# A change to a kernel

A Trainium2 kernel in Tile. Each change is traced through the code before it is run; then its result is given, and at the end why.

## The inputs

From the reference program:

~~~python
D_MODEL = 1024
BATCH = 1
SEQ = 1024
DEPTH = 1
MIX_WIDTH = D_MODEL
HG_WIDTH = MIX_WIDTH // 2
HG_HEAD_DIM = 128
HG_HEADS = HG_WIDTH // HG_HEAD_DIM
GL_WIDTH = MIX_WIDTH - HG_WIDTH
GL_HEADS = 4
GL_DV = GL_WIDTH // GL_HEADS
GL_DK = GL_DV // 2
GL_QK = GL_HEADS * GL_DK
GATE_RANK = 16
GATE_TAU = 16.0
CHUNK = 16
N_GROUPS = 8
EXPERTS_PER_GROUP = 8
N_EXPERTS = N_GROUPS * EXPERTS_PER_GROUP
TOP_K = 2
D_EXPERT = D_MODEL // 2
MOE_BLOCK = 128
DEEPNORM_ALPHA = (2.0 * DEPTH) ** 0.25
DEEPNORM_BETA = (8.0 * DEPTH) ** -0.25
LN_EPS = 1e-5
IN_SPLITS = (HG_WIDTH, HG_WIDTH, HG_WIDTH, HG_WIDTH, GL_QK, GL_QK, GL_WIDTH, GATE_RANK, GL_WIDTH)
IN_COLS = sum(IN_SPLITS)
kernel_name = 'hymba_hgrn2_gla_hmoe_deepnorm'
_drawn_inputs = setup_inputs
def setup_inputs(seed: int = 0) -> dict:
    key = jax.random.key(seed)
    ks = jax.random.split(key, 20)
    L = DEPTH
    f32 = jnp.float32
    def nrm(k, shape, scale):
        return jax.random.normal(k, shape, f32) * scale
    col_scale = jnp.concatenate([jnp.full((n,), DEEPNORM_BETA if i in (2, 6) else 1.0, f32)
                                 for i, n in enumerate(IN_SPLITS)])
    return {
        'x': nrm(ks[0], (BATCH, SEQ, D_MODEL), 1.0),
        'w_in': nrm(ks[1], (L, D_MODEL, IN_COLS), D_MODEL ** -0.5) * col_scale,
        'w_a2': nrm(ks[2], (L, GATE_RANK, GL_QK), GATE_RANK ** -0.5),
        'b_a': nrm(ks[3], (L, GL_QK), 0.1),
        'lb_logits': nrm(ks[4], (L + 1, HG_WIDTH), 0.5),
        'norm_h': 1.0 + nrm(ks[5], (L, HG_WIDTH), 0.02),
        'norm_g': 1.0 + nrm(ks[6], (L, GL_WIDTH), 0.02),
        'w_out': nrm(ks[7], (L, MIX_WIDTH, D_MODEL), MIX_WIDTH ** -0.5 * DEEPNORM_BETA),
        'ln1_g': 1.0 + nrm(ks[8], (L, D_MODEL), 0.02),
        'ln1_b': nrm(ks[9], (L, D_MODEL), 0.02),
        'w_group_router': nrm(ks[10], (L, D_MODEL, N_GROUPS), D_MODEL ** -0.5),
        'w_expert_router': nrm(ks[11], (L, D_MODEL, N_EXPERTS), D_MODEL ** -0.5),
        'w_gate': nrm(ks[12], (L, N_EXPERTS, D_MODEL, D_EXPERT), D_MODEL ** -0.5 * DEEPNORM_BETA),
        'w_up': nrm(ks[13], (L, N_EXPERTS, D_MODEL, D_EXPERT), D_MODEL ** -0.5 * DEEPNORM_BETA),
        'w_down': nrm(ks[14], (L, N_EXPERTS, D_EXPERT, D_MODEL), D_EXPERT ** -0.5 * DEEPNORM_BETA),
        'ln2_g': 1.0 + nrm(ks[15], (L, D_MODEL), 0.02),
        'ln2_b': nrm(ks[16], (L, D_MODEL), 0.02),
    }
def setup_inputs(seed=0):
    import zlib
    import numpy as np
    out = dict(_drawn_inputs(seed))
    spreads = {}
    factors = {'w_a2': 2.684,
     'b_a': 6.441,
     'norm_h': 8.0,
     'norm_g': 8.0,
     'ln1_g': 2.947,
     'ln1_b': 2.803,
     'ln2_g': 2.863,
     'ln2_b': 2.858}
    for name, (base, spread) in spreads.items():
        noise = np.random.default_rng([zlib.crc32(name.encode()), seed]).standard_normal(out[name].shape)
        drawn = base * np.exp(spread * noise) if base else spread * noise
        out[name] = __import__('jax').numpy.asarray(drawn.astype(out[name].dtype))
    for name, factor in factors.items():
        out[name] = (out[name] * factor).astype(out[name].dtype)
    return out
~~~

## The kernel

This version passes the check below. Parts that the changes do not touch are left out, as marked.

~~~python
from contextlib import ExitStack
import numpy as np
import concourse.bass as bass
import concourse.tile as tile
from concourse import mybir
from concourse._compat import with_exitstack
F32 = mybir.dt.float32
F32R = mybir.dt.float32r
BF = mybir.dt.bfloat16
I32 = mybir.dt.int32
AF = mybir.ActivationFunctionType
OP = mybir.AluOpType
AX = mybir.AxisListType
PSUM = bass.MemoryType.PSUM
T = 1024
D = 1024
NT = T // 128
KT = D // 128
NH = 8
NE = 64
FF = 512
CAP = 64
OVB = 128
NOV = 80
ALPHA = 2.0 ** 0.25
EPS = 1e-5
BIG = 4096.0
# ... lines 28 to 46 left out
def mixer_moe_kernel(ctx: ExitStack, tc: tile.TileContext, x_in, xT_in, wf_in, wv_in, wvg_in, wa2_in,
# ... lines 48 to 50 left out
    V, S, G, PE = nc.vector, nc.scalar, nc.gpsimd, nc.tensor
    cpool = ctx.enter_context(tc.tile_pool(name="consts", bufs=1))
    voap = ctx.enter_context(tc.tile_pool(name="voa", bufs=1))
    dram = ctx.enter_context(tc.tile_pool(name="dram", bufs=1, space=bass.MemoryType.DRAM))
    cst = cpool.tile([128, C_MSK], F32, name="cst")
    cols = cpool.tile([128, 66], F32, name="cols")
    ident = cst[:, C_ID:C_ID + 128]
    VOA = voap.tile([128, NT, NH, 128], F32, name="VOA")
    x1d = dram.tile([T, D], F32, name="x1d")
    yd = dram.tile([2 * T, D], F32, name="yd")
    lb = cpool.tile([128, 4], F32, name="lb")
    oml = cpool.tile([128, 4], F32, name="oml")
    def rstd_of(pool, var, n, nm):
        pad = dict(padded_shape=[128, 2 * NT])
        ve = pool.tile([128, n], F32, name=nm + "ve", **pad)
        V.tensor_scalar(ve, var, EPS, None, op0=OP.add)
        y = pool.tile([128, n], F32, name=nm + "y", **pad)
        t = pool.tile([128, n], F32, name=nm + "t", **pad)
        V.tensor_scalar(t.bitcast(I32), ve.bitcast(I32), 1, None, op0=OP.logical_shift_right)
# ... lines 70 to 75 left out
    def after(a, b, reason, kind=mybir.DependencyClass.Sync):
        tc.add_manual_dep(a.ins, b.ins.name, mybir.DependencyInfo(kind, mybir.DependencyReason.DATA), reason=reason)
    def order(a, b, reason):
        after(a, b, reason, mybir.DependencyClass.NoSync)
    xpool = tc.alloc_tile_pool(name="xT", bufs=1, side="right")
    xh = xpool.tile([128, KT, T], F32R, name="xh")
    xl = xpool.tile([128, KT, T], F32R, name="xl")
    psA = ExitStack()
    ps_tr = psA.enter_context(tc.tile_pool(name="ps_tr", bufs=3, space=PSUM))
    ps_ou = psA.enter_context(tc.tile_pool(name="ps_ou", bufs=3, space=PSUM))
    ps_proj = psA.enter_context(tc.tile_pool(name="ps_proj", bufs=2, space=PSUM))
    ps_sc = ps_tr
    gl = ExitStack()
    mc = gl.enter_context(tc.tile_pool(name="mixc", bufs=1))
    pers = gl.enter_context(tc.tile_pool(name="pers", bufs=1))
    g1 = gl.enter_context(tc.tile_pool(name="gla1", bufs=1))
    g2 = gl.enter_context(tc.tile_pool(name="gla2", bufs=2))
    small = gl.enter_context(tc.tile_pool(name="small", bufs=2))
    wst = tc.alloc_tile_pool(name="wst", bufs=2, side="right")
    wa2 = mc.tile([128, 256], F32, name="wa2")
    gaT = mc.tile([128, 256], F32, name="gaT")
    gahl = mc.tile([128, KT, 32], F32R, name="gahl")
    msk0 = mc.tile([128, 32], F32, name="msk0")
    mski = mc.tile([128, 160], I32, name="mski")
    zt = g2.tile([128, 512], F32, name="vt", bufs=2)[:, 0:256].bitcast(BF)
    V.memset(zt, 0.0)
    S.activation(zt[:, 0:1], zt[:, 0:1], AF.Sigmoid)
    zp = ps_tr.tile([128, 512], F32, name="trp")
    Kb = [pers.tile([128, T], F32, name=f"Kb{i}") for i in range(2)]
    Qb = [pers.tile([128, T], F32, name=f"Qb{i}") for i in range(2)]
    Ab = [pers.tile([128, NT, 128], F32, name=f"Ab{i}") for i in range(2)]
    Sg = [pers.tile([128, 256], F32, name=f"Sg{i}") for i in range(2)]
    ones = pers.tile([128, 128], F32, name="ones")
    queue, wts, late = [], {}, []
    done, count, cur, limit = [0], [0], [None], [0]
    def weights(i, parts=2):
# ... lines 112 to 114 left out
        hi = wst.tile([128, KT, 128], F32R, name="wh")
        lo = wst.tile([128, KT, 128], F32R, name="wl")
        m = KT // parts
        wts[i] = hi, lo
        for j in range(parts):
            ks = slice(j * m, j * m + m)
            raw = wst.tile([128, m, 128], F32, name="wr", bufs=1)
# ... lines 122 to 124 left out
    def block(i):
# ... lines 126 to 128 left out
        for n in range(2):
            ps = ps_proj.tile([128, 512], F32, name="pp")[:hi.shape[-1]]
# ... lines 131 to 139 left out
    def step():
# ... lines 141 to 153 left out
        return True
    def fill(n):
        end = count[0] + n
        while count[0] < end and step():
            pass
    def need(i):
        while done[0] <= i and step():
            pass
        while late:
            late.pop(0)[1]()
    def to_rows(h):
        def evac(ps, ts):
            vt = g2.tile([128, 512], F32, name="vt", bufs=2)
            S.copy(vt, ps)
            def turn():
                tp = ps_tr.tile([128, 4, 128], F32, name="trp")
                for i in range(4):
                    PE.transpose(tp[:, i], vt[:, i * 128:(i + 1) * 128], ident)
                V.tensor_copy(VOA[:, ts.start // 128:ts.stop // 128, h], tp)
            late.append((count[0] + 28, turn))
        return evac
    def gated(h):
        def evac(ps, ts):
            S.activation(ps, ps, AF.Silu)
            o = VOA[:, ts.start // 128:ts.stop // 128, h]
            V.tensor_tensor(o, o, ps.rearrange("p (a b) -> p a b", b=128), OP.mult)
        return evac
    def low_rank(ps, ts):
        for g in range(2):
            r = ts.start // 8 + 32 * g
            S.copy(gaT[r:r + 32], ps[:, g * 256:g * 256 + 256])
    kq = {}
    def k_tile(u):
        kq[u] = [g2.tile([128, T], F32, name=n) for n in ("k", "q")]
    def k_of(u):
        def evac(ps, ts):
            if ts.start == 0:
                k_tile(u)
            if u < 4:
                S.activation(kq[u][0][:, ts], ps, AF.Sigmoid)
            else:
                S.copy(kq[u][0][:, ts], ps)
        return evac
    def q_of(u):
        return lambda ps, ts: S.mul(kq[u][1][:, ts], ps, 128.0 ** -0.5 if u < 4 else 64.0 ** -0.5)
    at = {}
    def put(name, src, evac):
        at[name] = len(queue)
        queue.append((src, evac))
    def put_kq(u):
        f = 2 * u
        put(f"k{u}", wf_in[f], k_of(u))
        put(f"q{u}", wf_in[f + 1], q_of(u))
    def put_v(h):
        put(f"v{h}", (wv_in[h // 2] if h < 6 else wvg_in)[:, :, 128 * (h % 2):128 * (h % 2) + 128], to_rows(h))
    def put_gate(h):
        put(f"g{h}", wf_in[12 + h], gated(h))
# ... lines 211 to 225 left out
    def first_blocks():
        homes = ((g2, "osb"), (g2, "d"), (g2, "osb"), (g2, "d"), (g1, "KLt"), (g1, "QI"), (g2, "k"), (g2, "q"))
        xr = [pool.tile([128, KT, 128], F32, name=name) for pool, name in homes]
        raw = [g1.tile([128, KT, 128], F32, name=n) for n in ("lg", "P")]
        for i in range(2):
            wts[i] = [wst.tile([128, KT, 128], F32R, name=n) for n in ("wh", "wl")]
        def ks(i, parts=2):
            return slice(i * KT // parts, (i + 1) * KT // parts)
        def load_x(E, q, i, parts=2):
            E.dma_start(xr[q][:, ks(i, parts)], xT_in[q][:, ks(i, parts)])
        def load_w(E, w, i):
            E.dma_start(raw[w][:, ks(i)], queue[w][0][:, ks(i)])
        def split_w(w, i):
            hi, lo = wts[w]
            S.copy(hi[:, ks(i)], raw[w][:, ks(i)])
            V.tensor_tensor(lo[:, ks(i)], raw[w][:, ks(i)], hi[:, ks(i)], OP.subtract)
        def upper(q, i, parts, copy):
            return copy(xh[:, ks(i, parts), q * 128:q * 128 + 128], xr[q][:, ks(i, parts)])
        def lower(q, i, parts):
            ts = slice(q * 128, q * 128 + 128)
            return V.tensor_tensor(xl[:, ks(i, parts), ts], xr[q][:, ks(i, parts)], xh[:, ks(i, parts), ts], OP.subtract)
        Y = nc.sync
        load_w(S, 0, 0)
# ... lines 249 to 270 left out
        banks = [[ps_proj.tile([128, 512], F32, name="pp") for _ in range(2)] for _ in range(2)]
        def products(n, w, k, own, cs=slice(0, 512)):
            hi, lo = wts[w]
            ts = slice(n * 512 + cs.start, n * 512 + cs.stop)
            if own:
                PE.matmul(banks[n][w][:, cs], hi[:, k], xh[:, k, ts], start=(k == 0 and cs.start == 0), stop=False)
                PE.matmul(banks[n][w][:, cs], lo[:, k], xh[:, k, ts], start=False, stop=False)
            else:
                PE.matmul(banks[n][w], hi[:, k], xl[:, k, ts], start=False, stop=(k == KT - 1))
                if k == KT - 1:
                    queue[w][1](banks[n][w], ts)
        for h in range(2):
            for k in range(KT)[ks(0)]:
                products(0, 0, k, True, slice(256 * h, 256 * h + 256))
        for own in (True, False):
            for i in range(2):
                for w in range(own and i == 0, 2):
                    for k in range(KT)[ks(i)]:
                        products(0, w, k, own)
        for w in range(2):
            for own in (True, False):
                for k in range(KT):
                    products(1, w, k, own)
        done[0] = 2
        weights(2)
    def setup():
        ac = g1.tile([128, 512], F32, name="acc")
        mskf, gar = ac[:, 0:160], ac[:, 256:384].rearrange("p (k n) -> p k n", n=16)
        nc.sync.dma_start(mskf, const_in[:, C_MSK:])
        nc.sync.dma_start(gar, wvg_in[:, :, 256:272])
        nc.sync.dma_start(wa2, wa2_in)
        sm = small.tile([128, 4], F32, name="sm", bufs=1)
        e0 = small.tile([128, 4], F32, name="e0", bufs=1)
        e1 = small.tile([128, 4], F32, name="e1", bufs=1)
# ... lines 305 to 323 left out
    def prepare(u):
        k, q = kq[u]
        lg = g1.tile([128, T], F32, name="lg")
        P = g1.tile([128, T], F32, name="P")
        ready[u] = q, k, lg, P
        if u < 4:
            V.tensor_scalar(k, k, oml[:, u:u + 1], lb[:, u:u + 1], op0=OP.mult, op1=OP.add)
            S.activation(lg, k, AF.Ln)
            yield
            V.tensor_scalar(k, k, -1.0, 1.0, op0=OP.mult, op1=OP.add)
        else:
            p = u - 4
            ba = cols[:, 8 + p:9 + p]
            e = g2.tile([128, T], F32, name="d")
            for n in range(4):
                ts = slice(n * 256, (n + 1) * 256)
                zp_ = ps_proj.tile([128, 256], F32, name="pp")
                r = slice(32 * n, 32 * n + 32)
                PE.matmul(zp_, wa2[r, p * 128:(p + 1) * 128], gaT[r], start=True, stop=True)
                S.activation(e[:, ts], zp_, AF.Abs, bias=ba)
                V.tensor_scalar(lg[:, ts], zp_, ba, 0.0, op0=OP.add, op1=OP.min)
            yield
            S.activation(e, e, AF.Exp, scale=-1.0)
            S.activation(e, e, AF.Ln, bias=1.0)
            G.tensor_tensor(lg, lg, e, OP.subtract)
        yield
        for c in range(NT):
            cs = slice(c * 128, (c + 1) * 128)
            V.tensor_tensor_scan(P[:, cs], ones, lg[:, cs], 0.0, OP.mult, OP.add)
            if c % 2:
                yield
    def gla(u, n_0, n_lv, n_ch, before, during):
        h0, nh, sc = (u, 1, 1.0) if u < 4 else (2 * u - 4, 2, 1.0 / 16.0)
        q, k, lg, P = ready.pop(u)
        dk = 128 // nh
        W = nh * 128
        rows = [slice(hh * dk, (hh + 1) * dk) for hh in range(nh)]
        Pc = P.rearrange("p (c i) -> p c i", i=128)
        A = Ab
        KLt = g1.tile([128, NT, 128], F32, name="KLt")
        acc = g1.tile([128, nh, NT, 32], F32, name="acc", padded_shape=[128, 2, NT, 32])
# ... lines 365 to 367 left out
        def second(a, li):
            return a.rearrange("p c (n two h) -> p c n two h", two=2, h=1 << li)[:, :, :, 1] if li else a
        def masked(sps, li):
            for hh in range(nh):
                if li == 0:
                    V.tensor_tensor(acc[:, hh], sps[hh], msk0[:, None, :].to_broadcast([128, NT, 32]), OP.mult)
                else:
                    m = second(mski[:, None, 32 * li:32 * li + 32], li)
                    V.copy_predicated(second(acc[:, hh], li), m.to_broadcast([128, NT, 16 >> li, 1 << li]),
                                      sps[hh].rearrange("p c (n h) -> p c n h", h=1 << li))
        def banks(shape):
            n = shape[0] * shape[1]
            return [(ps_sc.tile([128, 512], F32, name="trp") if hh == 0 else ps_ou.tile([128, 512], F32, name="ou"))
                    [:, :n].rearrange("p (c t) -> p c t", c=shape[0]) for hh in range(nh)]
        made = {}
        def level(li):
# ... lines 384 to 388 left out
            if li == 0:
                lo_ = lg.rearrange("p (b two) -> p b two", two=2)[:, :, 1]
                e = g2.tile([128, T], F32, name="d")
# ... lines 392 to 398 left out
            else:
                nb = T // (2 * h)
                e = g2.tile([128, T], F32, name="d")
# ... lines 402 to 405 left out
                kp = V.tensor_tensor(Kv[:, :, 0], kv[:, :, 0], ev[:, :, 0], OP.mult)
                if li == 1 and carried:
                    order(kp, carried[-1], "the state of the unit in front goes first")
                G.tensor_tensor(ev[:, :, 1], Pv[:, :, 1], ref, OP.subtract)
# ... lines 410 to 412 left out
        def scores(li, Kt, Qt):
            if li < 5:
                sp = banks([NT, 16 if li else 32])
                for c in range(NT):
                    for hh in range(nh):
                        for j in range(4):
                            o = c * 128 + 32 * j
                            PE.matmul(sp[hh][32 * j:32 * j + 32, c], Kt[rows[hh], o:o + 32],
                                      second(Qt[rows[hh], None, o:o + 32], li)[:, 0], start=True, stop=True)
                masked(sp, li)
                if li == 4:
                    for hh in range(nh):
                        for j in range(4):
                            d_ = slice(32 * j, 32 * j + 32)
                            (G.tensor_copy if hh == 0 else S.copy)(A[hh][d_, :, d_], acc[d_, hh])
            elif li == 5:
                sp = banks([4, 32])
                for c in range(NT):
                    for hh in range(nh):
                        for b in range(2):
                            o = c * 128 + 64 * b
                            u_ = 64 * b + 32 * (c % 2)
                            PE.matmul(sp[hh][u_:u_ + 32, c // 2], Kt[rows[hh], o:o + 32],
                                      Qt[rows[hh], o + 32:o + 64], start=True, stop=True)
                for hh in range(nh):
                    for b in range(2):
# ... lines 439 to 441 left out
            elif nh == 1:
                sp = ps_sc.tile([128, 4, 64], F32, name="trp")
                for c in range(NT):
                    o = c * 128
                    u_ = 64 * (c % 2)
                    PE.matmul(sp[u_:u_ + 64, c // 2], Kt[:, o:o + 64], Qt[:, o + 64:o + 128], start=True, stop=True)
                for e in range(2):
                    S.copy(A[0][0:64, e::2, 64:128], sp[64 * e:64 * e + 64])
            else:
                sp = banks([NT, 64])
                for c in range(NT):
                    o = c * 128
                    for hh in range(nh):
                        PE.matmul(sp[hh][rows[hh], c], Kt[rows[hh], o:o + 64], Qt[rows[hh], o + 64:o + 128], start=True,
                                  stop=True)
                for hh in range(nh):
                    S.copy(A[hh][0:64, :, 64:128], sp[hh][rows[hh]])
        QI = g1.tile([128, T], F32, name="QI")
        gdec = small.tile([128, NT], F32, name="gdec")
        dd = {}
        def decayed_q():
            S.activation(QI, P, AF.Exp, scale=sc)
            order(V.tensor_copy(gdec, QI.rearrange("p (c i) -> p c i", i=128)[:, :, 127]), made[5], "scores go first")
            order(V.tensor_tensor(QI, q, QI, OP.mult), made[5], "scores go first")
        def decayed_k():
            d = dd[0] = g1.tile([128, T], F32, name="lg")
            G.tensor_tensor(d.rearrange("p (c i) -> p c i", i=128), Pc[:, :, 127:128].to_broadcast([128, NT, 128]),
                            Pc, OP.subtract)
            S.activation(d, d, AF.Exp, scale=sc)
            order(V.tensor_tensor(d, k, d, OP.mult), made[3], "scores go first")
        def turn_k(half):
            tp = ps_tr.tile([128, 4, 128], F32, name="trp")
            for i in range(4):
                c = half * 4 + i
                PE.transpose(tp[:, i], dd[0][:, c * 128:(c + 1) * 128], ident)
            S.copy(KLt[:, half * 4:half * 4 + 4], tp)
        kqs = {0: level(0)}
        fill(n_0)
        for li in range(7):
            if li < 6:
# ... lines 482 to 493 left out
        osb = [g2.tile([128, NT, 128], F32, name="osb") for _ in range(nh)]
        ssq2 = small.tile([128, 2, NT], F32, name="ssq")[:, :nh]
# ... lines 496 to 501 left out
        def state(c, up):
# ... lines 503 to 506 left out
            for hh in range(nh):
                r = slice(hh * dk, (hh + 1) * dk)
                w = slice(hh * 128, (hh + 1) * 128)
                if c == 0:
                    V.tensor_copy(Sn[r, w], up[r])
# ... lines 512 to 514 left out
        state(0, ps_ou.tile([128, 512], F32, name="ou")[:, 256:384])
        for c in range(NT):
            cs = slice(c * 128, (c + 1) * 128)
            ou = ps_ou.tile([128, 512], F32, name="ou")
            op = ou[:, :W]
            if c:
                PE.matmul(op, QI[:, cs], states[c - 1][:, :W], start=True, stop=False)
            for hh in range(nh):
                PE.matmul(op[:, hh * 128:(hh + 1) * 128], A[hh][:, c], VOA[:, c, h0 + hh], start=(c == 0),
# ... lines 524 to 526 left out
            for hh in range(nh):
                w = slice(hh * 128, (hh + 1) * 128)
                junk = small.tile([128, 128], BF, name="junk")
                S.activation(junk, op[:, w], AF.Square, accum_out=ssq[hh][:, c:c + 1])
                V.tensor_copy(osb[hh][:, c], op[:, w])
            next(steps, None)
            fill(n_ch)
        for _ in steps:
            pass
        def norm():
            sq = ssq2.rearrange("p h c -> p (h c)")
            V.tensor_scalar(sq, sq, 1.0 / 128, None, op0=OP.mult)
            rs = rstd_of(small, sq, nh * NT, "n").rearrange("p (h c) -> p h c", h=nh)
            for hh in range(nh):
                V.tensor_tensor(osb[hh], osb[hh], rs[:, hh, :, None].to_broadcast([128, NT, 128]), OP.mult)
        turns = [norm]
        for hh in range(nh):
            def turn(half, hh=hh):
                gain = cols[:, 10 + h0 + hh:11 + h0 + hh]
                tp = ps_tr.tile([128, 4, 128], F32, name="trp")
                for i in range(4):
                    PE.transpose(tp[:, i], osb[hh][:, half * 4 + i], ident)
                V.tensor_scalar(VOA[:, half * 4:half * 4 + 4, h0 + hh], tp, gain, None, op0=OP.mult)
            turns += [lambda half=half, turn=turn: turn(half) for half in range(2)]
        return turns
    def mixer():
        limit[0] = at["g6"]
        for i in range(12):
            PE.matmul(zp, zt[:, 0:128], zt, start=True, stop=True)
        first_blocks()
        setup()
# ... lines 558 to 568 left out
    tb = ctx.enter_context(tc.tile_pool(name="tables", bufs=1, reuse_waits="tile"))
    rank = tb.tile([128, NT, 2], F32, name="rank")
    gatev = tb.tile([128, NT, 2], F32, name="gatev")
    oh12 = tb.tile([128, 2, NT, NE], BF, name="oh12")
    oh1, oh2 = oh12[:, 0], oh12[:, 1]
    msum = tb.tile([128, NE], F32, name="msum")
    trib = tb.tile([128, 128], BF, name="trib")
    oneb = tb.tile([128, 128], BF, name="oneb")
# ... lines 577 to 581 left out
    gidx = tb.tile([128, NE // 2], I32, name="gidx")
    oidx = tb.tile([128, NE // 2], I32, name="oidx")
    tokf = tb.tile([128, NE // 2], F32, name="tokf")
    gcol = tb.tile([128, NE // 2], F32, name="gcol")
    b1 = ExitStack()
    woh, wol = {}, {}
    def load_wout(k, raws, bufs=None):
        for c in range(0, D, 512):
            cs = slice(c, c + 512)
            raw = raws.tile([128, 512], F32, name="raw", bufs=bufs)
            nc.sync.dma_start(raw, wout_in[k * 128:(k + 1) * 128, cs])
            S.copy(woh[k][:, cs], raw)
            V.tensor_tensor(wol[k][:, cs], raw, woh[k][:, cs], OP.subtract)
    W1N, W2N = 4, 4
    w2p = ctx.enter_context(tc.tile_pool(name="w2", bufs=W2N, reuse_waits="tile"))
    for k in range(0, KT, 2):
        wt = w2p.tile([128, 2, 2, D], F32R, name="w2u")
        for j in range(2):
            woh[k + j], wol[k + j] = wt[:, j, 0], wt[:, j, 1]
    ohp = b1.enter_context(tc.tile_pool(name="ohp", bufs=2, reuse_waits="tile"))
    def split(t, half):
        ot = VOA[:, t, 4 * half:4 * half + 4].rearrange("p h d -> p (h d)")
        oh = ohp.tile([128, 512], F32R, name="oh")
        ol = ohp.tile([128, 512], F32R, name="ol")
        S.copy(oh, ot)
        G.tensor_tensor(ol, ot, oh, OP.subtract)
        return oh, ol
    with tc.tile_pool(name="wor", bufs=4, reuse_waits="tile") as wor:
        for k in range(4):
            load_wout(k, wor)
        early = [split(t, 0) for t in range(2)]
    fill(1000)
    psA.close()
    wst.release()
    xpool.release()
    rp = b1.enter_context(tc.tile_pool(name="rp", bufs=2, reuse_waits="tile"))
    sp2 = b1.enter_context(tc.tile_pool(name="sp2", bufs=2, reuse_waits="tile"))
    wr = rp.tile([128, KT, 72], F32, name="wr", bufs=1)
    S.dma_start(wr, wr_in)
    w1p = ctx.enter_context(tc.tile_pool(name="w1", bufs=W1N, side="right", reuse_waits="tile"))
    preR = tc.alloc_tile_pool(name="preR", bufs=1, side="right", reuse_waits="tile")
    rows = preR.tile([128, 4, 2, 512], F32, name="w3u")
# ... lines 624 to 626 left out
    for e in range(0, NE, 2):
        units += [(w_, e + (b ^ (e // 2 % 2))) for w_ in (wg_in, wu_in, wd_in) for b in range(2)]
    NU = 6 * npair
    utile = {}
    def load_unit(i):
        if i >= NU:
            return None
        src, e = units[i]
        shape = [128, 4, D] if src is wd_in else [128, KT, FF]
        if i in (4, 5, 14):
            t = (preL if i == 5 else preR).tile(shape, F32, name="w3u")
        else:
            r = (i if i < 4 else i - 2 if i < 14 else i - 3) % (W1N + W2N)
            t = (w1p if r < W1N else w2p).tile(shape, F32, name="w1u" if r < W1N else "w2u")
        sv = src[e].rearrange("(p c) n -> p c n", c=4 if src is wd_in else KT)
        utile[i] = t
        if i < NU - NSPL:
            return nc.sync.dma_start(t, sv)
        if i % 2 == 0:
            pend.append((t, sv))
            return None
        for a_, b_ in ((0, 2), (2, 3), (3, 4)) if i == NU - 1 else ((0, 2), (2, 4)) if src is wd_in else ((0, 4), (4, KT)):
            for t_, s_ in (pend[-1], (t, sv)):
                d = nc.sync.dma_start(t_[:, a_:b_], s_[:, a_:b_])
        return d
    def load_after(i):
        if i not in (5, 14):
            load_unit(i + W1N + W2N + (2 if i < 5 else 1 if i < 14 else 0))
    pend = []
    NSPL = 12
    psB = ExitStack()
    ps_h = psB.enter_context(tc.tile_pool(name="ps_h", bufs=4, space=PSUM))
    ps_xt = psB.enter_context(tc.tile_pool(name="ps_xt", bufs=2, space=PSUM))
    ps_l = psB.enter_context(tc.tile_pool(name="ps_l", bufs=1, space=PSUM))
    ps_t = psB.enter_context(tc.tile_pool(name="ps_t", bufs=1, space=PSUM))
    tabp = ps_t.tile([128, NE], F32, name="tabp")
    def router(t):
        lt = lgt.pop(t)
        el = lt[:, 8:72].rearrange("p (g e) -> p g e", g=8)
        tl = lambda n, w, d=F32: sp2.tile([128, w], d, name=n)
# ... lines 667 to 671 left out
        sel = sp2.tile([128, 8, 8], F32, name="sel")
# ... lines 673 to 677 left out
        rtop[t] = V.tensor_tensor(oh12[:, :, t], expert[:, None, :].to_broadcast([128, 2, NE]),
                                  ei[:, 0:2, None].to_broadcast([128, 2, NE]), OP.is_equal)
        m = sp2.tile([128, NE], BF, name="m", bufs=3)
        msb = sp2.tile([128, NE], BF, name="msb", bufs=3)
# ... lines 682 to 686 left out
        enc = sp2.tile([128, 2], F32, name="enc", bufs=3)
# ... lines 688 to 710 left out
    def ranks(t, E=V):
        m, msb, enc = mt.pop(t)
        R = ps_l.tile([128, NE], F32, name="lp")
        PE.matmul(R, oneb, msb, start=True, stop=False)
        PE.matmul(R, trib, m, start=False, stop=True)
        rhs = sp2.tile([128, 2, 2, 2, 32], F32, name="rhs", bufs=1)
        ov = oh12[:, :, t].rearrange("p j (a b) -> p j b a", b=2)
        wide = lambda a: a[:, :, None, None].to_broadcast([128, 2, 2, 32])
        own = t == NT - 1
        if own:
            E.tensor_tensor(rhs[:, :, :, 0], ov, wide(enc), OP.mult)
        ops = []
        for j, oh in enumerate((oh1, oh2)):
            jk = sp2.tile([128, NE], BF, name="jk")
            ops.append(V.scalar_tensor_tensor(jk, oh[:, t], 1.0, R, op0=OP.mult, op1=OP.mult,
                                              accum_out=rank[:, t, j:j + 1]))
        if not own:
            E.tensor_tensor(rhs[:, :, :, 0], ov, wide(enc), OP.mult)
        so = sp2.tile([128, 2, CAP], F32, name="so", bufs=1)
        V.tensor_tensor(so, slots[:, None, :].to_broadcast([128, 2, CAP]),
                        rank[:, t, :, None].to_broadcast([128, 2, CAP]), OP.is_equal)
        if not own:
            E.tensor_tensor(rhs[:, :, :, 1], ov, wide(gatev[:, t]), OP.mult)
        rst[t] = so, rhs
        return ops
    def table_part(k, dst):
        so, rhs = rst[NT - 1]
        for j in range(2):
            for b in range(2):
                PE.matmul(dst[64 * b:64 * b + 64], so[:, j], rhs[:, j, b, k], start=(k == 1 and j == 0), stop=(j == 1))
    def tables(t):
        so, rhs = rst.pop(t)
        for j in range(2):
            for b in range(2):
                PE.matmul(tabp[64 * b:64 * b + 64], so[:, j], rhs[:, j, b].rearrange("p k a -> p (k a)"),
                          start=(t == 0 and j == 0), stop=False)
    hpt, mt, lgt, rtop, rst = {}, {}, {}, {}, {}
    def load_res(t):
        return nc.sync.dma_start(rt[t], x_in[t * 128:(t + 1) * 128].rearrange("p (a n) -> p a n", a=2))
    def w_out(t, half, ohl, behind=None):
        oh, ol = ohl
        hpt[t] = [ps_h.tile([128, 512], F32, name="hp") for _ in range(2)]
        for n, hp in enumerate(hpt[t]):
            ns = slice(n * 512, (n + 1) * 512)
            for i in range(4):
                k = 4 * half + i
                ks = slice(i * 128, i * 128 + 128)
                PE.matmul(hp, oh[:, ks], woh[k][:, ns], start=(i == 0), stop=False)
                PE.matmul(hp, oh[:, ks], wol[k][:, ns], start=False, stop=False)
                end = PE.matmul(hp, ol[:, ks], woh[k][:, ns], start=False, stop=(i == 3))
                if behind and i == 1 - n:
                    order(end, behind, "the router of the tile before goes first")
    def first_sum(t):
        r, hp = rt[t], hpt.pop(t)
        for n in range(2):
            V.scalar_tensor_tensor(r[:, n], r[:, n], ALPHA, hp[n], op0=OP.mult, op1=OP.add)
    def norm1(t):
        r, hp = rt[t], hpt.pop(t)
        st = sp2.tile([128, 2, 6], F32, name="st")
        for n in range(2):
            V.tensor_tensor(r[:, n], r[:, n], hp[n], OP.add)
            V.bn_stats(st[:, n], r[:, n])
        first = t % 2 == 0 and t < NT - 2
        if first:
            mvs[t + 1] = sp2.tile([128, 2, 2], F32, name="mv", bufs=2)
        mv2 = mvs[t + 1] if first else mvs.pop(t) if t < NT - 2 else sp2.tile([128, 1, 2], F32, name="mv1", bufs=2)
# ... lines 777 to 781 left out
        tl = lambda name: sp2.tile([128, n], F32, name=name + str(n))
        ve, hv, g, nrs, rs, nm = [tl(n_) for n_ in ("ve", "hv", "ge", "nrs", "rs", "nm")]
        V.tensor_scalar(ve, var, EPS, None, op0=OP.add)
        V.tensor_scalar(g.bitcast(I32), ve.bitcast(I32), 1, None, op0=OP.logical_shift_right)
# ... lines 786 to 798 left out
    def scaled_rows(t):
        r = rt[t]
        rs, nm, _ = stats[t]
        for n in range(2):
            S.activation(r[:, n], r[:, n], AF.Identity, bias=nm, scale=rs)
        S.dma_start(x1d[t * 128:(t + 1) * 128].rearrange("p (a n) -> p a n", a=2), r)
    def logits(t):
        r = rt[t]
        tps = []
        for half in range(2):
            tp = ps_xt.tile([128, 4, 128], F32, name="xtp")
# ... lines 810 to 812 left out
        lp = (ps_h.tile([128, 512], F32, name="hp") if t > NT - 3 else ps_l.tile([128, 72], F32, name="lp"))[:, :72]
        for half in range(2):
            xt = rp.tile([128, 4, 128], F32, name="xt", bufs=2)
# ... lines 816 to 820 left out
        lg = sp2.tile([128, 72], F32, name="lg", bufs=3)
# ... lines 822 to 826 left out
        V.scalar_tensor_tensor(lg, lp, rs, lg, op0=OP.mult, op1=OP.add)
        lgt[t] = lg
        return end
    csb = rp.tile([128, 2, 72], F32, name="csb", bufs=1)
    xa, xb = [rp.tile([128, 4, 128], F32, name="xt", bufs=2).rearrange("p a b -> p (a b)") for _ in range(2)]
# ... lines 832 to 843 left out
    slots = sp2.tile([128, CAP], F32, name="slots", bufs=1)
# ... lines 845 to 847 left out
    expert = sp2.tile([128, NE], F32, name="expert", bufs=1)
# ... lines 849 to 852 left out
    big2 = sp2.tile([128, 2], F32, name="big2", bufs=1)
# ... lines 854 to 859 left out
    for t in range(NT):
# ... lines 861 to 871 left out
        if t == 1:
            csp = ps_l.tile([128, 2, 72], F32, name="lp")
# ... lines 874 to 880 left out
        last = t == NT - 1
# ... lines 882 to 914 left out
    noff = tb.tile([128, NE // 2], F32, name="noff")
# ... lines 916 to 922 left out
    gt = ps_l.tile([128, 72], F32, name="lp")[:, 0:32]
    table_part(1, gt)
    V.scalar_tensor_tensor(noff, noff, 1.0, tokf, op0=OP.mult, op1=OP.add)
# ... lines 926 to 931 left out
    ps_g = mp.enter_context(tc.tile_pool(name="ps_g", bufs=2, space=PSUM))
    ps_y = mp.enter_context(tc.tile_pool(name="ps_y", bufs=2, space=PSUM))
    ps_x = mp.enter_context(tc.tile_pool(name="ps_x", bufs=2, space=PSUM))
    ps_c = mp.enter_context(tc.tile_pool(name="ps_c", bufs=2, space=PSUM))
    m1 = ctx.enter_context(tc.tile_pool(name="m1", bufs=1, reuse_waits="tile"))
    for xg in xgs[:2]:
        G.memset(xg, 0.0)
    mw = ctx.enter_context(tc.tile_pool(name="mw", bufs=2, reuse_waits="tile"))
    preL = tc.alloc_tile_pool(name="preL", bufs=1, reuse_waits="tile")
    yrings = []
    def yring(side):
        yrings.append(ctx.enter_context(tc.tile_pool(name="ys" + side, bufs=2, side=side, reuse_waits="tile")))
    load_unit(8)
    def gather(dst, idx):
        return G.indirect_dma_start(out=dst, out_offset=None, in_=x1d,
                             in_offset=bass.IndirectOffsetOnAxis(ap=idx, axis=0),
                             bounds_check=T - 1, oob_is_err=False)
    def scatter(dst, idx, src, rows):
        return G.indirect_dma_start(out=dst, out_offset=bass.IndirectOffsetOnAxis(ap=idx, axis=0),
                             in_=src, in_offset=None, bounds_check=rows - 1, oob_is_err=False)
    def transposed(src, halves=(0, 1)):
        xt = xts.rearrange("p (c s) -> p c s", c=KT)
        sv = src.rearrange("p (k c) -> p c k", c=KT)
        for half in halves:
            tp = ps_x.tile([128, 4, 128], F32, name="tp")
            for i in range(4):
                PE.transpose(tp[:, i], sv[:, half * 4 + i], ident)
            for i in range(4):
                c = half * 4 + i
                S.activation(xt[:, c], tp[:, i], AF.Identity, bias=cols[:, 42 + c:43 + c], scale=cols[:, 34 + c:35 + c])
        return xt
    def product(gp, up):
        sg = mw.tile([128, FF], F32, name="sg", bufs=1)
        S.activation(sg, gp, AF.Silu)
        V.tensor_tensor(sg, sg, up, OP.mult)
        return sg
    def hidden(sg):
        hp = ps_x.tile([128, 4, 128], F32, name="tp")
        sv = sg.rearrange("p (k c) -> p c k", c=4)
        for c in range(4):
            PE.transpose(hp[:, c], sv[:, c], ident)
        hT = mw.tile([128, 4, 128], F32, name="hT", bufs=1)
        V.tensor_copy(hT, hp)
        return hT
    def scaled(yps, n, gate_col, yh, yl):
        ns = slice(n * 512, (n + 1) * 512)
        S.mul(yh[:, ns], yps[n], gate_col)
        V.scalar_tensor_tensor(yl[:, ns], yps[n], gate_col, yh[:, ns], op0=OP.mult, op1=OP.subtract)
    def norm2(o, stats_of, w, root=None):
        mv = mw.tile([128, 2], F32, name="mv")
        V.bn_aggr(mv, stats_of.rearrange("p a b -> p (a b)"))
        ve, hv, g, rs = [mw.tile([128, 1], F32, name=n_) for n_ in ("zve", "zhv", "zg", "zy")]
        V.tensor_scalar(ve, mv[:, 1:2], EPS, None, op0=OP.add)
        V.tensor_scalar(hv, mv[:, 1:2], EPS, -0.5, op0=OP.add, op1=OP.mult)
        if root:
            S.activation(g, ve, AF.Sqrt)
            for n in range(2):
                ns = slice(n * 512, (n + 1) * 512)
                V.scalar_tensor_tensor(o[:, ns], root[n], mv[:, 0:1], w[0][:, ns], op0=OP.subtract, op1=OP.mult)
            V.reciprocal(rs, g)
# ... lines 992 to 999 left out
        return V.scalar_tensor_tensor(o, o, rs, w[1], op0=OP.mult, op1=OP.add)
    over = m1.tile([128, 1], I32, name="over")
    onum = m1.tile([128, 1], I32, name="onum")
    def count_check():
        msb = mw.tile([128, NE], BF, name="omsb", bufs=1)
        V.tensor_copy(msb, msum)
        cnt = ps_x.tile([128, NE], F32, name="tp")
        PE.matmul(cnt, oneb, msb, start=True, stop=True)
        f = mw.tile([128, NE], F32, name="omax", bufs=1)
        V.tensor_scalar(f, cnt, float(CAP), None, op0=OP.is_gt)
        V.tensor_reduce(over, f, AX.X, OP.max)
    one1 = m1.tile([128, 1], F32, name="one1")
    def gained(E, o):
        first = E.tensor_tensor(o, o, ln1[0], OP.mult)
        E.tensor_tensor(o, o, ln1[1], OP.add)
        return first
    GP = 4
    def group_rows(g):
        w = mw.tile([128, GP, 128], F32, name="sg", bufs=1)
        V.tensor_tensor(w, ident[:, None, :].to_broadcast([128, GP, 128]),
                        tokf[:, GP * g:GP * g + GP, None].to_broadcast([128, GP, 128]), OP.mult)
        tp = ps_x.tile([128, GP, 128], F32, name="tp")
        PE.matmul(tp.rearrange("p a b -> p (a b)"), one1.to_broadcast([128, 128]), w.rearrange("p a b -> p (a b)"),
                  start=True, stop=True)
        trow = mw.tile([128, GP, 128], F32, name="trow", bufs=1)
        S.copy(trow, tp)
        return trow
    def masks(trow, p, end=None):
        ms = []
        for q in range(p - p % GP, end or p + 1):
            m = mw.tile([128, 128], F32R, name="same", bufs=5)
            V.tensor_scalar(m, trow[:, p % GP], tokf[:, q:q + 1], None, op0=OP.is_equal)
            ms.append((q, m))
        return ms
    def add_rows(cps, ms, part=None):
        ops = [(n, q, m, j, i) for n in range(2) for j, (q, m) in enumerate(ms) for i in range(2)]
        for n, q, m, j, i in ops[part] if part else ops:
            PE.matmul(cps[n], m, ys[q][:, i, n * 512:(n + 1) * 512], start=(not part and j == 0 and i == 0),
                      stop=(not part and j == len(ms) - 1 and i == 1))
    def finish_rows(p, cps):
        xg = xgs[p % 3]
        st = mw.tile([128, 2, 6], F32, name="st")
        if p == npair - 1:
            for n in range(2):
                V.bn_stats(st[:, n], cps[n])
            norm2(xg, st, ln2, cps)
        else:
            for n in range(2):
                ns = slice(n * 512, (n + 1) * 512)
                V.scalar_tensor_tensor(xg[:, ns], xg[:, ns], ALPHA, cps[n], op0=OP.mult, op1=OP.add)
                V.bn_stats(st[:, n], xg[:, ns])
            norm2(xg, st, ln2)
        outs.append(scatter(out, oidx[:, p:p + 1], xg, T))
        return outs[-1]
# ... lines 1054 to 1059 left out
    def pairs():
        def spread(j, pool, name):
            tp = pool.tile([128, 4, 128], F32, name=name)
            for k in range(4):
                PE.matmul(tp[:, k], cols[:, 34 + 4 * j + k:35 + 4 * j + k].to_broadcast([128, 128]), ident, start=True,
                          stop=True)
            order(V.tensor_copy(lns[j // 2].rearrange("p (q c) -> p c q", c=8)[:, 4 * (j % 2):4 * (j % 2) + 4], tp), tabs,
                  "the tables go first")
        for j, (pool, name) in enumerate(((ps_g, "gu"), (ps_g, "gu"), (ps_y, "yp"), (ps_y, "yp"), (ps_c, "cp"),
                                          (ps_c, "cp"))):
            spread(j, pool, name)
        last = npair - 1
        xt, cps, ms, trow = transposed(xgs[0]), None, None, None
        for p in range(npair):
            if p < last:
                fetch = gather(xgs[(p + 1) % 3], gidx[:, p + 1:p + 2])
            gp = ps_g.tile([128, FF], F32, name="gu")
            up = ps_g.tile([128, FF], F32, name="gu")
            cps = [ps_c.tile([128, 512], F32, name="cp") for _ in range(2)] if p else None
            if p == last:
                g_ = gained(G, xgs[p % 3])
                add_rows(cps, ms)
                sent = finish_rows(p - 1, cps)
                order(sent, g_, "the residual of the last rows is ready early")
                own = w1p.tile([128, 2, D], F32, name="w1u")
                V.tensor_scalar(own[:, 1, 0:128], trow[:, p % GP], tokf[:, p:p + 1], None, op0=OP.is_equal)
                V.tensor_scalar(own[:, 1, 128:256], ident, ALPHA, None, op0=OP.mult)
                ms, cl = masks(trow, p, p), [ps_c.tile([128, 512], F32, name="cp") for _ in range(2)]
            for u, dst in ((0, gp), (2, up)):
                for c in range(KT):
                    if p == last and u == 2 and c == KT // 2:
                        for n in range(2):
                            PE.matmul(cl[n], own[:, 1, 128:256], xgs[p % 3][:, n * 512:(n + 1) * 512], start=True,
                                      stop=False)
                    for b in range(2):
                        PE.matmul(dst[64 * b:64 * b + 64], xt[:, c, 64 * b:64 * b + 64], utile[6 * p + u + b][:, c],
                                  start=(c == 0), stop=(c == KT - 1))
                for b in range(2):
                    load_after(6 * p + u + b)
                if u == 0:
                    sg = mw.tile([128, FF], F32, name="sg", bufs=1)
                    silu = S.activation(sg, gp, AF.Silu)
                    if p == last:
                        order(S.activation(mw.tile([128, 1], F32, name="zve"), one1, AF.Sqrt), silu, "one table, then the other")
                    if 0 < p < last:
                        add_rows(cps, ms)
                        sent = finish_rows(p - 1, cps)
                        if p == last - 1:
                            dr = G.drain()
                            order(dr, sent, "the rows that are complete go first")
                            order(dr, fetch, "all gathers are behind it")
            if p < last:
                g_ = gained(G, xgs[p % 3])
            if 0 < p < last:
                order(g_, sent, "the rows that are complete go first")
            V.tensor_tensor(sg, sg, up, OP.mult)
            if p == 0:
                spread(6, ps_c, "cp")
                spread(7, ps_c, "cp")
            if p < last:
                transposed(xgs[(p + 1) % 3], (0,))
            if p == last:
                add_rows(cl, ms, slice(0, 4))
            hT = hidden(sg)
            if p == last:
                add_rows(cl, ms, slice(4, 12))
            if p % GP and p < last:
                ms = masks(trow, p)
            yps = [ps_y.tile([128, 512], F32, name="yp") for _ in range(2)]
            if p == 2:
                preR.release()
                yring("right")
            if 0 < p < last:
                ys[p] = yrings[p // 2 % 2].tile([128, 2, D], F32R, name="y")
            def down(n, c):
                for b in range(2):
                    PE.matmul(yps[n][64 * b:64 * b + 64], hT[:, c, 64 * b:64 * b + 64],
                              utile[6 * p + 4 + b][:, c, n * 512:(n + 1) * 512], start=(c == 0), stop=(c == 3))
            if p < last - 1:
                for n in range(2):
                    for c in range(4):
                        down(n, c)
                    if n == 0:
                        xt = transposed(xgs[(p + 1) % 3], (1,))
                        if p % GP == 0:
                            trow = group_rows(p // GP)
                            ms = masks(trow, p)
                    if p:
                        scaled(yps, n, gcol[:, p:p + 1], ys[p][:, 0], ys[p][:, 1])
                if p == 0:
                    preL.release()
                    yring("left")
                    ys[p] = yrings[0].tile([128, 2, D], F32R, name="y")
                    for n in range(2):
                        scaled(yps, n, gcol[:, p:p + 1], ys[p][:, 0], ys[p][:, 1])
            else:
                if p < last:
                    xt = transposed(xgs[(p + 1) % 3], (1,))
                for c in range(4):
                    for n in range(2):
                        down(n, c)
                if p < last:
                    for n in range(2):
                        scaled(yps, n, gcol[:, p:p + 1], ys[p][:, 0], ys[p][:, 1])
            for b in range(2):
                load_after(6 * p + 4 + b)
            if p == npair // 2:
                count_check()
        y = own[:, 0]
        S.mul(y[:, 0:512], yps[0], gcol[:, last:last + 1])
        V.tensor_scalar(y[:, 512:D], yps[1], gcol[:, last:last + 1], None, op0=OP.mult)
        for n in range(2):
            PE.matmul(cl[n], own[:, 1, 0:128], y[:, n * 512:(n + 1) * 512], start=False, stop=True)
        finish_rows(last, cl)
    with tc.manual_schedule(engines={mybir.EngineType.PE}):
        pairs()
    def block_tables():
        bt = w1p.tile([128, 4096], F32, name="w1u")
        at = [0]
        def t1(w):
            at[0] += w
            return bt[:, at[0] - w:at[0]]
        mg = msum[0:1].rearrange("p (g e) -> p g e", g=8)
        V.tensor_tensor(mg, mg, first_slot(1), OP.subtract)
        msb = mw.tile([128, NE], BF, name="omsb", bufs=1)
        V.tensor_copy(msb, msum)
        cnt = ps_x.tile([128, NE], F32, name="tp")
        PE.matmul(cnt, oneb, msb, start=True, stop=True)
        nb, inc, st_ = t1(NE), t1(NE), t1(NE)
        V.tensor_scalar(nb, cnt, 0.0, None, op0=OP.is_gt)
        for k in range(1, 8):
            V.scalar_tensor_tensor(nb, cnt, float(OVB * k), nb, op0=OP.is_gt, op1=OP.add)
        one = t1(NE)
# ... lines 1193 to 1205 left out
        V.tensor_scalar(odd, oexp, 1, 1, op0=OP.logical_shift_right, op1=OP.bitwise_and)
# ... lines 1207 to 1209 left out
        for j, oh in enumerate((oh1, oh2)):
            pr = mw.tile([128, NT, NE], F32, name="sg", bufs=1)
# ... lines 1212 to 1216 left out
        V.tensor_scalar(fl, rk, float(OVB), None, op0=OP.is_ge)
# ... lines 1218 to 1220 left out
        for j, oh in enumerate((oh1, oh2)):
            pr = mw.tile([128, NT, NE], F32, name="sg", bufs=1)
# ... lines 1223 to 1225 left out
        op_ = ps_x.tile([128, 2, NOV], F32, name="tp")
        for q in range(NT * 2):
            t, j = divmod(q, 2)
            so = t1(OVB)
            V.tensor_scalar(so, cst[:, C_SL128:C_SL128 + OVB], sl[:, q:q + 1], None, op0=OP.is_equal)
            rhs = bt[:, 3456:3456 + 2 * NOV].rearrange("p (a b) -> p a b", a=2)
            en = t1(1)
# ... lines 1233 to 1244 left out
    def block(i):
        ei = nc.values_load(oexp[0:1, bass.ds(i, 1)], engines=(mybir.EngineType.SP,), min_val=0, max_val=NE - 1,
                            skip_runtime_bounds_check_because="counts of compares with 63 experts' ends")
        oi = mw.tile([128, 2], I32, name="oi", bufs=1)
        oc = mw.tile([128, 1], F32, name="oc", bufs=1)
# ... lines 1250 to 1255 left out
        gp = ps_g.tile([128, FF], F32, name="gu")
        up = ps_g.tile([128, FF], F32, name="gu")
        for src, dst in ((wg_in, gp), (wu_in, up)):
            wt = w2p.tile([128, KT, FF], F32, name="w2u")
# ... lines 1260 to 1263 left out
        wt = w2p.tile([128, 4, D], F32, name="w2u")
        nc.sync.dma_start(wt, wd_in[bass.ds(ei, 1)].rearrange("e (p c) n -> p (e c) n", c=4))
        yo = xgs[1]
        for n in range(2):
            ns = slice(n * 512, (n + 1) * 512)
            yp = ps_y.tile([128, 512], F32, name="yp")
# ... lines 1270 to 1273 left out
    def block_sums():
        for t in range(NT):
# ... lines 1276 to 1283 left out
            st = mw.tile([128, 2, 6], F32, name="st")
# ... lines 1285 to 1291 left out
    with tc.For_i(0, nfl):
        ovt = w1p.tile([128, 4, NOV], F32, name="w1u")
# ... lines 1294 to 1301 left out
_INS = ("x", "xT", "wf", "wv", "wvg", "wa2", "cols", "wout", "ln", "wr", "wg", "wu", "wd", "const")
# ... lines 1303 to 1334 left out
def kernel(**inputs):
# ... lines 1336 to 1340 left out
    for name in _INS:
        a = lay[name]
        arrays[f"in_{name}_dram"] = a
        args.append(nc.dram_tensor(f"in_{name}_dram", a.shape, mybir.dt.from_np(a.dtype), kind="ExternalInput").ap())
    args.append(nc.dram_tensor("out_0_dram", (T, D), F32, kind="ExternalOutput").ap())
# ... lines 1346 to 1350 left out
~~~

## The check

Each version is built for the chip and then run in the instruction-level simulator with its race detector on. The run must end, and the outputs must be finite and agree with the reference within bounds. A version can fail by a data race, a semaphore race, a deadlock, NaN or inf, wrong values, a read of memory that it has not written, or a refusal by the build. The simulator fills memory that was never written with NaN and refuses most reads of bytes that still belong to an earlier tile. Tile gives a tile its slot at its first write; tiles of one tag take their slots in the order in which the code first writes them, while other ready work may be reordered; a deadlock over slots is found when the kernel is built.

## Change 1, to the kernel above

~~~diff
--- before.py
+++ after.py
@@ -335,14 +335,17 @@
             p = u - 4
             ba = cols[:, 8 + p:9 + p]
             e = g2.tile([128, T], F32, name="d")
-            for n in range(4):
-                ts = slice(n * 256, (n + 1) * 256)
-                zp_ = ps_proj.tile([128, 256], F32, name="pp")
-                r = slice(32 * n, 32 * n + 32)
-                PE.matmul(zp_, wa2[r, p * 128:(p + 1) * 128], gaT[r], start=True, stop=True)
+            for h in range(2):
+                ts = slice(h * 512, (h + 1) * 512)
+                zp_ = ps_tr.tile([128, 512], F32, name="trp")
+                for n in (2 * h, 2 * h + 1):
+                    r = slice(32 * n, 32 * n + 32)
+                    PE.matmul(zp_[:, n % 2 * 256:n % 2 * 256 + 256], wa2[r, p * 128:(p + 1) * 128], gaT[r], start=True,
+                              stop=True)
+                    fill(4 - 4 * (n % 2))
                 S.activation(e[:, ts], zp_, AF.Abs, bias=ba)
                 V.tensor_scalar(lg[:, ts], zp_, ba, 0.0, op0=OP.add, op1=OP.min)
-            yield
+                yield
             S.activation(e, e, AF.Exp, scale=-1.0)
             S.activation(e, e, AF.Ln, bias=1.0)
             G.tensor_tensor(lg, lg, e, OP.subtract)
@@ -645,7 +648,8 @@
         if i % 2 == 0:
             pend.append((t, sv))
             return None
-        for a_, b_ in ((0, 2), (2, 3), (3, 4)) if i == NU - 1 else ((0, 2), (2, 4)) if src is wd_in else ((0, 4), (4, KT)):
+        cuts = (0, 2, 3, 4) if i == NU - 1 else (0, 4, 6, KT) if i == NU - 3 else (0, 2, 4) if src is wd_in else (0, 4, KT)
+        for a_, b_ in zip(cuts, cuts[1:]):
             for t_, s_ in (pend[-1], (t, sv)):
                 d = nc.sync.dma_start(t_[:, a_:b_], s_[:, a_:b_])
         return d
@@ -1078,16 +1082,16 @@
             cps = [ps_c.tile([128, 512], F32, name="cp") for _ in range(2)] if p else None
             if p == last:
                 g_ = gained(G, xgs[p % 3])
+                own = w1p.tile([128, 2, D], F32, name="w1u")
+                V.tensor_scalar(own[:, 1, 0:128], trow[:, p % GP], tokf[:, p:p + 1], None, op0=OP.is_equal)
+                V.tensor_scalar(own[:, 1, 128:256], ident, ALPHA, None, op0=OP.mult)
                 add_rows(cps, ms)
                 sent = finish_rows(p - 1, cps)
                 order(sent, g_, "the residual of the last rows is ready early")
-                own = w1p.tile([128, 2, D], F32, name="w1u")
-                V.tensor_scalar(own[:, 1, 0:128], trow[:, p % GP], tokf[:, p:p + 1], None, op0=OP.is_equal)
-                V.tensor_scalar(own[:, 1, 128:256], ident, ALPHA, None, op0=OP.mult)
                 ms, cl = masks(trow, p, p), [ps_c.tile([128, 512], F32, name="cp") for _ in range(2)]
             for u, dst in ((0, gp), (2, up)):
                 for c in range(KT):
-                    if p == last and u == 2 and c == KT // 2:
+                    if p == last and u == 2 and c == 0:
                         for n in range(2):
                             PE.matmul(cl[n], own[:, 1, 128:256], xgs[p % 3][:, n * 512:(n + 1) * 512], start=True,
                                       stop=False)
~~~

### Trace

1. The hunks.
- Hunk 1, `prepare(u)`, branch u ≥ 4: four `[128, 256]` PSUM tiles of tag `pp` become two `[128, 512]` tiles of tag `trp` in `ps_tr`; two matmuls per tile with `fill(4 - 4 * (n % 2))` after each; the reads widen to 512 columns; the `yield` moves into the loop.
- Hunk 2, `load_unit`: cut list rewritten as `cuts`; unit NU − 3 gets three pieces on dim 1 of its `w1u`/`w2u` tile.
- Hunk 3, `pairs`, p == last: `own` (tag `w1u`) and its two VectorE writes move ahead of `add_rows`/`finish_rows`.
- Hunk 4: the `start=True` matmuls into `cl[n]` (tag `cp`) move from c = 4 to c = 0 of u = 2.

2. Hunk 1, the loop by hand. The tile is 512 × 4 = 2048 bytes per partition, one bank.
- h = 0: ts = 0:512; n = 0, r = 0:32, columns 0:256, `fill(4)`; n = 1, r = 32:64, columns 256:512, `fill(0)`.
- h = 1: ts = 512:1024; n = 2, r = 64:96, columns 0:256; n = 3, r = 96:128, columns 256:512.
Token mapping: `low_rank` writes `gaT[r:r + 32]` with `r = ts.start // 8 + 32 * g`, so rows 0, 32, 64, 96 hold tokens 0:256, 256:512, 512:768, 768:1024. Column 256 of tile h = 1 is token 768, from n = 3. The old ts for n = 3 was 768:1024; they match. All 512 columns are written before `S.activation(e[:, ts], zp_, ...)`.

3. Does the second `start=True` spoil the first half? The Trainium skill page "PSUM — Partial Sum Buffer" states that the first-matmul flag clears the written-bits over the bank, not the data, and that uncovered bytes stay readable. Both matmuls are `start=True, stop=True` and nothing accumulates afterwards, so columns 0:256 keep their values.

4. Hunk 1, the two writers of one bank. `wa2[r, ...]` and `gaT[r]` start at partition 32n with K = 32. The Trainium skill page "TensorE: Matmul & The Clock Gate" states that the row of the tile position comes from the operands' start partition, and that matmuls in distinct row groups run concurrently, starting about 4 ns apart. So n = 0 is row tile 0 and n = 1 is row tile 32; both outputs cover partitions 0:128 of the same tile, hence the same bank and all four quadrants. In the old code each n had its own `pp` tile, and two live tiles do not share a bank. The PSUM page states that different row tiles may not access one bank at the same time, that software must synchronize them, and that disjoint columns do not help. Question: what orders matmul n = 1 after the completion of matmul n = 0?
- Data dependency: columns 0:256 and 256:512 are disjoint; inputs are only read. None.
- Tile serializes same-bank pairs of two engines; two TensorE instructions get queue order only.
- No `after(...)` is added.
- `fill(4)` calls `step()` until `count[0]` has risen by four or `step()` is false. `step` and `block` are partly left out. What is printed shows that `fill` may emit nothing: `while count[0] < end and step()` ends at once when `step()` is false, and `limit[0] = at["g6"]` bounds the queue. Whatever it emits targets `pp` tiles with its own inputs. Even when filler matmuls land between the pair, that is spacing by queue position and no semaphore.
Finding: two row tiles write one bank with no completion wait between them; this happens for (0, 32) and (64, 96), for u = 4 and u = 5.

5. How the rest of the kernel treats this hazard, as a cross-check on the reading. In `scores`, `banks()` gives hh = 0 a `trp` tile and hh = 1 an `ou` tile, and for nh = 2 the operands are `Kt[rows[hh], ...]` with rows 0:64 and 64:128. Each row tile has its own bank there; the writes `sp[hh][32 * j:32 * j + 32, c]` differ only in column tile. The new `zp_` breaks that separation.

6. Hunk 1, slots. `trp` has `bufs=3`. `zp_` takes a slot at matmul n = 0 and releases it after the Abs and the `tensor_scalar`. Inside `fill(4)` a late `turn` may write a `tp` of tag `trp`, released by its `V.tensor_copy`; it needs one of the two other slots. The readers of `zp_` need `e` (tag `d`) and `lg` as before; the holders of `d` and `lg` from the earlier unit lie partly in `level`, left out. The `yield` comes after both readers, so no `zp_` is held across it. The printed lines show no cycle. ScalarE and VectorE both read `zp_`; Tile serializes that same-bank pair. The extra `yield` makes 7 instead of 6, and `for _ in steps: pass` drains the remainder.

7. Hunk 2. Units per pair: gate, gate, up, up, down, down. i = NU − 3 is index 3, odd, an up unit of shape `[128, 8, 512]`, partner `pend[-1]` = NU − 4, also up. Cuts (0,4), (4,6), (6,8) cover 0:8. i = NU − 1: (0,2), (2,3), (3,4), unchanged; other down units (0,2), (2,4); others (0,4), (4,8). Every slice is loaded once.

8. Hunk 3. `trow` for p = last comes from `group_rows` at an earlier p with p % 4 == 0; `tokf` and `ident` are written earlier. `own`'s place among `w1u` first writes: `add_rows` and `finish_rows` allocate no `w1u`, so the tag order is the same. With npair = 32, NU = 192, r = (i − 3) % 8: units 186 to 191 give r = 7, 0, 1, 2, 3, 4. Units 187 to 190 are `w1u` and fill all four slots; they were traced by `load_after(i)` with i + 8 during p = 29 and 30. So `own` waits for unit 187's release, after the u = 0 matmuls of p = 31. Now the VectorE writes of `own` are traced ahead of `finish_rows(30)`. On TensorE the manual order is `add_rows(cps, ms)`, then u = 0. `add_rows` needs `ms`, `ys` and `cp` slots from earlier work; u = 0 needs `xt`, unit 186/187 and a `gu` slot freed at p = 30. None waits on `finish_rows(30)` or `own`. The slot of 187 is freed, and no cycle forms.

9. Hunk 4. At u = 2, c = 0, `cl[n]` needs both `cp` slots, held by `cps` until `finish_rows(30)` reads them on VectorE, and `own[:, 1, 128:256]`. Both depend only on TensorE work earlier in the order (`add_rows`, u = 0), and `gained(G, xgs[1])` precedes. `cl[n]` lies in other banks than `up`, so its `start=True` leaves `up`'s bits alone; the later `add_rows(cl, ...)` parts accumulate on it with `start` false. A stall at most.

10. Weighing. Hunks 2 to 4 close on printed lines. The one fault found is step 4: matmuls of row tiles 0 and 32, then 64 and 96, write one `trp` bank with queue order only. The uncertainty is whether the matmuls from `fill(4)` always sit between them and whether the detector accepts that as ordering. A slot deadlock over `trp` is possible but not shown. The forecast is a PSUM bank conflict reported as a data race in `prepare(4)`.

Verdict before the run: it fails with a data race (chance of passing: 36 in 100).

### Result

The version failed with a data race.

~~~text
PsumBankConflict: PSUM bank conflict (core 0): PE WRITE(trp_2857) and the earlier PE WRITE(trp_2857) both use PSUM bank 1, partitions 0-31, and nothing orders them: the earlier instruction is PE instruction #1782 and engine PE is only synchronized with PE instructions through #1766. PSUM collision: two Tensor Engine matmuls from different row tiles (stationary operands at SBUF partitions 0 and 32, tiling mode 32x128) write the same PSUM bank quadrant (partitions 0-127 and 0-127) without ordering. The PE array runs different row tiles of one tiling mode concurrently; on trn2 this is NRT error 1004 (PSUM_COLLISION) at 4 or more fp32 columns per matmul and silently wrong sums at 1-2 columns.
Prior Instruction I-2858 :  PE Matmult wait:S[DMAHW5_49]>=48 out=[dt.float32@trp_2857_set:[[512, 128], [1, 256]]] in=[dt.float32@gaT_103_set:[[256, 32], [1, 256]], dt.float32@wa2_102_set:[[256, 32], [1, 128]]] start_tensor_calc=True stop_tensor_calc=True tile_size=(32, 128) tile_position=(0, 0) 
Current Instruction I-2874 :  PE Matmult out=[dt.float32@trp_2857_set+256:[[512, 128], [1, 256]]] in=[dt.float32@gaT_103_set+8192:[[256, 32], [1, 256]], dt.float32@wa2_102_set+8192:[[256, 32], [1, 128]]] start_tensor_calc=True stop_tensor_calc=True tile_size=(32, 128) tile_position=(32, 0)  update:S[PE_49]+=6
~~~

## Trying a fix

Step 4 found it: I-2858 at `tile_position=(0, 0)` and I-2874 at (32, 0) write columns 0:256 and 256:512 of `trp_2857` in bank 1. A repair needs a bank per row tile; separate `trp` tiles supply it for all four n and keep `fill` and `yield` in place.

~~~diff
--- before.py
+++ after.py
@@ -337,13 +337,12 @@
             e = g2.tile([128, T], F32, name="d")
             for h in range(2):
-                ts = slice(h * 512, (h + 1) * 512)
-                zp_ = ps_tr.tile([128, 512], F32, name="trp")
                 for n in (2 * h, 2 * h + 1):
+                    ts = slice(n * 256, (n + 1) * 256)
+                    zp_ = ps_tr.tile([128, 256], F32, name="trp")
                     r = slice(32 * n, 32 * n + 32)
-                    PE.matmul(zp_[:, n % 2 * 256:n % 2 * 256 + 256], wa2[r, p * 128:(p + 1) * 128], gaT[r], start=True,
-                              stop=True)
+                    PE.matmul(zp_, wa2[r, p * 128:(p + 1) * 128], gaT[r], start=True, stop=True)
                     fill(4 - 4 * (n % 2))
-                S.activation(e[:, ts], zp_, AF.Abs, bias=ba)
-                V.tensor_scalar(lg[:, ts], zp_, ba, 0.0, op0=OP.add, op1=OP.min)
+                    S.activation(e[:, ts], zp_, AF.Abs, bias=ba)
+                    V.tensor_scalar(lg[:, ts], zp_, ba, 0.0, op0=OP.add, op1=OP.min)
                 yield
             S.activation(e, e, AF.Exp, scale=-1.0)
~~~

Each row tile now writes its own bank, and a reused `trp` slot waits for the two readers, which waited for their matmul. The ranges of `ts` are again the four of the passing kernel. The new risk is four `trp` first writes per unit instead of two, over three slots; each is held only until its Abs and `tensor_scalar`, so a slot cycle is unlikely. A fault of the later hunks may have been hidden, but steps 7 to 9 close them on printed lines. Chance of passing: 86 in 100.

The patched version passed the check.

The run confirms that a `trp` tile for each n cures the conflict; the patched version was not run on a chip. It gives up the 512-column reads. "A repair needs a bank per row tile" is too strong: an explicit drain between the two matmuls could also order them, untried. Step 8 closes hunk 3 with npair = 32, which is not printed. No run tested hunks 2 to 4 alone.

## Why change 1 failed

The rule that decides is in the Trainium skill page "PSUM — Partial Sum Buffer": different row tiles of one tiling mode must not write one bank × quadrant unsynchronized, disjoint columns included. A chip can be harmed where the two matmuls overlap in time: the page reports error 1004 from 4 fp32 columns per matmul. Before the change a separate `pp` tile for each n protected these matmuls, since live tiles never share a bank and a reused slot waits for its readers.

The trace in hindsight. Step 4 decided it, and its finding holds. The result settles the doubt of step 10: `fill(4)` did not count as ordering. The pair (64, 96) was not reached. The unit was u = 4: the message reads `wa2` at offsets 0 and 8192, and p = 1 would add 128 to each. Step 4's remarks on what `fill` emits rested on left-out `step` and `block`, and its claim that whatever it emits targets `pp` tiles disagrees with step 6, which lets a late `turn` write a `trp` tile; the finding does not rest on it. Step 6 rested on left-out `level`; the failing version was built, so no slot deadlock over `trp` was found. Steps 8 and 9 (its `xgs[1]`) assumed npair = 32, which is not printed, so the claim of step 10 that hunks 2 to 4 close on printed lines was too strong. The patched version keeps the `load_unit` and `pairs` edits and passed, in line with steps 7 to 9. The trace named no second fault, and none showed.

To carry over. When a change merges PSUM tiles so that several matmuls write column ranges of one bank, check the start partition of each matmul's operands. If they differ (different row tiles of one tiling mode) and the outputs share a 32-partition quadrant, disjoint columns and unrelated matmuls traced in between do not order the writes for the race detector.
